# A change to a kernel

A Trainium2 kernel in raw Bass. Each change is traced through the code before it is run; then its result is given, and at the end why.

## The inputs

From the reference program:

~~~python
D_MODEL = 1024
BATCH = 1
SEQ = 128
DEPTH = 2
DEC_BATCH = 1
DEC_SEQ = 256
PAST_LEN = 128
GRID_W = 64
EPS = 1e-6
MLA_HEADS = 16
Q_RANK = 384
KV_RANK = 128
NOPE_DIM = 64
ROPE_DIM = 32
V_DIM = 64
ROPE_THETA = 10000.0
Q_BLOCK = 128
SSD_HEADS = 16
SSD_HEAD_DIM = 64
SSD_INNER = SSD_HEADS * SSD_HEAD_DIM
SSD_GROUPS = 2
SSD_STATE = 128
SSD_CONV_W = 5
SSD_CHUNK = 128
SSD_XBC = SSD_INNER + 2 * SSD_GROUPS * SSD_STATE
CONV_CH = 1024
CONV_W = 31
PEER_HEADS = 8
PEER_DQ = 256
N_KEYS = 128
N_EXPERTS = N_KEYS * N_KEYS
PEER_TOPK = 16
PEER_BLOCK = 128
N_BRANCH = 3
OFF_CQ = 0
OFF_CKV = OFF_CQ + Q_RANK
OFF_KR = OFF_CKV + KV_RANK
OFF_Z = OFF_KR + ROPE_DIM
OFF_XBC = OFF_Z + SSD_INNER
OFF_DT = OFF_XBC + SSD_XBC
OFF_GLU = OFF_DT + 2 * SSD_HEADS
N_IN = OFF_GLU + 2 * CONV_CH
kernel_name = "hybrid_mla_ssd_conv_peer_diffusion_step"
~~~

The reference program's inputs, by name, type and shape:

~~~text
x_prompt: float32 [1, 128, 1024]
x_sample: float32 [1, 256, 1024]
c: float32 [1, 1024]
cache_ckv: float32 [1, 2, 128, 128]
cache_krope: float32 [1, 2, 128, 32]
state_ssd_fwd: float32 [1, 2, 16, 64, 128]
state_ssd_bwd: float32 [1, 2, 16, 64, 128]
c_ctx: float32 [1024]
w_mod: float32 [2, 1024, 6144]
b_mod: float32 [2, 6144]
g_norm1: float32 [2, 1024]
g_norm2: float32 [2, 1024]
w_in: float32 [2, 1024, 5184]
w_gate: float32 [2, 1024, 3072]
b_gate: float32 [2, 3072]
g_q_norm: float32 [2, 384]
w_uq: float32 [2, 384, 1536]
g_kv_norm: float32 [2, 128]
w_ukv: float32 [2, 128, 2048]
w_attn_out: float32 [2, 1024, 1024]
ssd_conv_w: float32 [2, 5, 1536]
ssd_conv_b: float32 [2, 1536]
ssd_dt_bias: float32 [2, 2, 16]
ssd_a_log: float32 [2, 2, 16]
ssd_d: float32 [2, 16]
g_ssd_norm: float32 [2, 1024]
w_ssd_out: float32 [2, 1024, 1024]
cv_dw_w: float32 [2, 31, 1024]
cv_dw_b: float32 [2, 1024]
cv_ln_g: float32 [2, 1024]
cv_ln_b: float32 [2, 1024]
w_cv_pw2: float32 [2, 1024, 1024]
w_out: float32 [2, 1024, 1024]
w_peer_q: float32 [2, 1024, 2048]
peer_keys: float32 [2, 2, 128, 128]
peer_u: float32 [2, 16384, 1024]
peer_v: float32 [2, 16384, 1024]
g_final: float32 [1024]
~~~

## The kernel

This version passes the check below. Parts that the changes do not touch are left out, as marked.

~~~python
import math
from contextlib import ExitStack
import numpy as np
import concourse.bass as bass
from concourse import mybir
ALU = mybir.AluOpType
ACT = mybir.ActivationFunctionType
AX = mybir.AxisListType
F32 = mybir.dt.float32
U32 = mybir.dt.uint32
P = 128
D = 1024
# ... lines 13 to 15 left out
TOK = T * P
# ... lines 17 to 25 left out
PH, TOPK, NKEYS = 8, 16, 128
SLOTS = PH * TOPK
# ... lines 28 to 42 left out
BANKS = 8
class Groups:
    def __init__(self):
        self.names, self.by, self.banks, self.before = [], [], [], []
        self.rotation, self.turn, self.held = list(range(BANKS)), 0, {}
    def rotate(self, banks):
        self.rotation, self.turn = list(banks), 0
    def add(self, name, by):
        b = self.rotation[self.turn % len(self.rotation)]
        self.turn += 1
        self.names.append(name)
        self.by.append(by)
        self.banks.append(b)
        self.before.append(self.held.get(b))
        self.held[b] = name
    def number(self, name):
        return self.index[name]
    def close(self):
        self.index = {n: i for i, n in enumerate(self.names)}
        assert len(self.index) == len(self.names)
# ... lines 63 to 67 left out
    def bank(self, name):
        return self.banks[self.number(name)]
# ... lines 70 to 86 left out
SUMS = 4
# ... lines 88 to 103 left out
def ssd_order():
    units = [(t, d, g) for t, d in SSD_UNITS for g in range(SG)]
    for i in range(len(units) + 1):
# ... lines 107 to 109 left out
        if i in LATE_UNITS:
            yield "MOD", LATE_SSD[1 + LATE_UNITS.index(i)]
# ... lines 112 to 121 left out
    t, d, _ = u
# ... lines 123 to 127 left out
def plan():
    G = Groups()
# ... lines 130 to 137 left out
    for what, i in first_norm_order():
        if what == "mod":
# ... lines 140 to 177 left out
    for step, h in attention_order():
# ... lines 179 to 195 left out
    for step, u in ssd_order():
# ... lines 197 to 201 left out
        elif step not in ("AB0", "AB1"):
# ... lines 203 to 216 left out
    for step, i in front_order():
        if step == "OUT":
# ... lines 219 to 224 left out
            G.add(("pq0", i), "act")
            use(("big", W_PQ + i), ("pq0", i))
# ... lines 227 to 233 stand in the diff
                    G.add(("spread", 0, u, c), "act")
    acc = [G.held[b] for b in ACC]
    G.rotate(range(6))
    for step, t, i in expert_order():
        if step == "PQ":
            G.add(("pq", i), "act")
            use(queries_chunk(i), ("pq", i))
        if step == "PERM":
            G.add(("perm", t, i), "dve")
        if step == "SPREAD":
# ... lines 244 to 246 left out
        if step == "SCORES":
            G.add(("ps", t, i), "act")
# ... lines 249 to 252 left out
NB = SLOTS // BATCH
# ... lines 254 to 256 left out
OUT_LATER = [(1, 1), (0, 2), (1, 2)]
def front_order():
    for h, t in OUT_FIRST:
        yield "OUT", (h, t)
    yield "N2", 0
    yield "PQ0", 0
    yield "PS", 0
# ... lines 264 to 287 stand in the diff
    for n, (r, q, a) in enumerate(gather_order(t)):
        if at.get(a) is None or quads[at[a]] != (r, a):
# ... lines 290 to 295 left out
def spread_of(t):
    quads, first, last = spreads(t)
    out = []
# ... lines 299 to 306 stand in the diff
ROW_C, ROW_G, ROW_E, ROW_S = 10, 11, 12, 13
ROWS = 14
# ... lines 309 to 312 left out
while len(ROW_OF) < T * SLOTS:
    ROW_OF += [0, 1, 6, 7, 2, 3, 8, 9, 4, 5, ROW_C]
ROW_OF = ROW_OF[:T * SLOTS - 10] + [9, ROW_C, 4, 5, 6, 7, 0, 1, ROW_E, ROW_C]
def last_batch(k, tiles=T):
    return max(n for n in range(tiles * SLOTS) if ROW_OF[n] == k) // BATCH
def use_before(own):
    return max((n for n in range(own) if ROW_OF[n] == ROW_OF[own]), default=None)
def expert_order():
    m = 0
# ... lines 322 to 333 stand in the diff
                return own * b / (FIRST_TODO - 1)
            if t == 0:
                return own + (total - own) * (b + 1 - FIRST_TODO) / (NB - 2 - FIRST_TODO)
            return total * (b + 1) / (NB - 4)
        for b in range(NB):
            yield "DOTS", t, b
            us = tuple(u for u in range(len(quads)) if first[u] // BATCH == b + 1)
            if us:
                yield "SPREAD", t, us
            for _ in range(QUERIES[b] if t == 0 and b < len(QUERIES) else 0):
                yield "PQ", None, QUERY_ORDER[m]
                m += 1
            if b == NB - 1 and t < T - 1:
                yield "SPREAD", t + 1, (0, 1)
            yield "SUM", t, b
            if b == NB - 1 and t < T - 1:
                yield "SPREAD", t + 1, (2, 3)
            while done < total and done < due(b):
                yield todo[done]
                done += 1
        yield "OUT", t, None
def gelu_first():
    held = []
    for step, t, i in expert_order():
        if step == "PQ":
            held.append((step, t, i))
            continue
        yield step, t, i
        if step == "SUM":
            yield from held
            held = []
    assert not held
# ... lines 366 to 382 left out
class Kernel:
    def __init__(self, nc, io):
        self.nc, self.io = nc, io
        self.G, self.chunks, self.last, self.acc_before = plan()
        self.extra = self.chunks.index(("big", W_PQ + 1))
# ... lines 388 to 390 left out
        self.hn = nc.alloc_sbuf_tensor("hn", [P, T, D], F32)
# ... lines 392 to 394 left out
        self.pool_n = 30300
        self.ring0 = RING * CHUNK
        self.arena = nc.alloc_sbuf_tensor("arena", [P, self.ring0 + self.pool_n], F32)
        self.ps = [nc.alloc_psum_tensor(f"bank{b}", [P, 512], F32) for b in range(BANKS)]
# ... lines 399 to 409 left out
        self.S = Sems(nc, NAMES + [f"weights_landed{i}" for i in range(RING)] + [f"sums_landed{i}" for i in range(SUMS)])
        self.sums = nc.dram_tensor("sums_scratch", (2, 96, P), F32, kind="Internal").ap()
    def at(self, off, *shape):
        n = int(np.prod(shape))
        assert off + n <= self.pool_n, (off, shape)
        v = self.arena[:, self.ring0 + off:self.ring0 + off + n]
        if len(shape) == 2:
            v = v.rearrange("p (a b) -> p a b", a=shape[0])
        if len(shape) == 3:
            v = v.rearrange("p (a b c) -> p a b c", a=shape[0], b=shape[1])
        return v
# ... lines 421 to 427 stand in the diff
        return (RING if beside else self.turn(n) % RING) * CHUNK
    def turn(self, n):
# ... lines 430 to 433 left out
    def load_weights(self, sp, l, upto):
        io = self.io
        while self.loaded < min(upto, len(self.chunks)):
# ... lines 437 to 442 left out
            if r >= RING:
                old = next(i for i in range(n) if i != self.extra and self.turn(i) == r - RING)
# ... lines 445 to 461 left out
    def wait_weights(self, pe, chunk):
        n = self.chunks.index(chunk)
# ... lines 464 to 472 left out
    def bank(self, name):
        return self.ps[self.G.bank(name)]
    def wait_bank(self, pe, name):
        assert self.G.names[self.pe_at] == name, (self.G.names[self.pe_at], name)
        self.pe_at += 1
        old = self.G.reused(name)
        if old is not None:
            self.wait_taken(pe, old)
    def wait_taken(self, eng, name):
        by, n = self.G.taken(name)
        eng.wait_ge(self.S[by + "_took"], n)
# ... lines 484 to 487 left out
    def took(self, ins, name):
        by, n = self.G.taken(name)
        self.takes[by] += 1
        assert self.takes[by] == n, (name, self.takes[by], n)
        ins.then_inc(self.S[by + "_took"], 1)
NAMES = ["perm_in", "masks","psum_full", "act_took", "dve_took", "norm_took", "dve_step", "act_step", "pool_step", "loads", "loads2",
# ... lines 494 to 497 left out
         "soft_in", "soft_exp", "x_out", "routed", "dot_done", "gelu_done", "z_ready", "v_done", "spread_ready", "acc_taken", "pads",
         "ctx_loads", "c_landed", "silu_c", "skip_ready", "extra_weights_landed", "norm_rows", "gate_loads", "early_open", "rstd_ready", "mod_done",
         "bias_landed", "mod_biased", "lat_var", "dta_ready", "key_loads", "sums_inverse", "weights_normal", "part_sums", "sums_stored", "decays_in", "gates_ready", "squares"]
def modulate_and_norm(K, l):
    nc, S, io = K.nc, K.S, K.io
# ... lines 503 to 508 left out
    K.dve_steps = steps
    with nc.Block() as block:
# ... lines 511 to 543 left out
        def _(pe):
            if l == 0:
                pe.wait_ge(S["silu_c"], 1)
            for what, i in first_norm_order():
                if what == "mod":
                    modulation_pe(K, pe, i)
                else:
# ... lines 551 to 554 left out
                    for k in range(4):
                        f = (4 * c + k) * P
                        mm = nc.tensor.transpose(K.bank(("n1", t, c))[:, k * P:(k + 1) * P], K.hn[:, t, f:f + P], K.ident)
# ... lines 558 to 565 left out
        def _(dve):
# ... lines 567 to 569 left out
            for t in range(T):
                nc.vector.tensor_scalar(K.hn[:, t, :], K.x[:, t, :], K.st[:, 3 + t:4 + t], None, ALU.mult).then_inc(S["h_ready"], 1)
# ... lines 572 to 604 left out
class LateModulation:
    def __init__(self, K, r, bias, gain):
        self.K, self.r, self.bias, self.gain = K, r, bias, gain
# ... lines 608 to 611 left out
        K = self.K
# ... lines 613 to 620 left out
        K = self.K
# ... lines 622 to 624 left out
        K = self.K
# ... lines 626 to 632 left out
    def finish(self, pool, n):
        K = self.K
        K.wait_taken(pool, ("mod", n))
        pool.wait_ge(K.S["bias_landed"], 16 * sum(1 + self.scales(i) for i in range(FIRST, n + 1)))
# ... lines 637 to 645 left out
def norm_act_stats(K, act, sq, which, before=0):
    nc, S = K.nc, K.S
# ... lines 648 to 655 left out
def norm_stats_dve(K, dve, which, before=0):
    nc, S = K.nc, K.S
# ... lines 658 to 664 left out
    nc, S = K.nc, K.S
# ... lines 666 to 671 left out
def norm2_act_take(K, act, tiles):
    for t in tiles:
        for c in range(2):
            name = ("n2", t, c)
            K.wait_full(act, name)
            K.took(K.nc.scalar.copy(K.hT[:, 4 * c:4 * c + 4, t * P:(t + 1) * P],
# ... lines 678 to 689 left out
def tokens(t, pad):
    a = [0, P + pad, 2 * P + pad][t]
    return slice(a, a + P)
def taps(K, dve, dst, src, wcol, bcol, width, length, m, done, ms):
    nc, S = K.nc, K.S
    before = {}
    for k in range(width):
        for j in ms:
# ... lines 698 to 702 left out
            elif bcol is None:
# ... lines 704 to 715 left out
def long_convolution(K, dve):
    uin, first = K.at(A_UIN, KD, UIN), K.at(A_CONV, 2, UOUT)
    rows = [first[:, 0, :], first[:, 1, :]] + conv_rows(K)[2:]
    for ms in CONV_PAIRS:
        K.wait_taken(dve, ("a", ms[1]))
        if ms[0]:
            dve.wait_ge(K.S["u_conv_done"], ms[0])
        yield from taps(K, dve, rows, uin, V_UW, V_UB, CW, UOUT, KD, "u_conv_done", ms)
CONV_GATE, CONV_LATENT, CONV_SCALE, CONV_XBC = 17, 56, 14, 10
def rope(K, dve, src, dst, scratch, heads, t, done=None):
    nc, S, steps = K.nc, K.S, K.dve_steps
    C = K.C[:, C_RC + 32 * (t - 1):C_RC + 32 * t].rearrange("p (a b n) -> p a b n", a=2, b=2)
    Z = K.C[:, C_RS + 32 * (t - 1):C_RS + 32 * t].rearrange("p (a b n) -> p a b n", a=2, b=2)
    for b in range(2):
        for a in range(2):
            s0 = src[:, :, 16 * a + 8 * (1 - b):16 * a + 8 * (1 - b) + 8]
            o0 = scratch[:, :, 16 * a + 8 * b:16 * a + 8 * b + 8]
            z0 = Z[:, a, b, :].unsqueeze(1).to_broadcast([P, heads, 8])
            n = steps(nc.vector.tensor_tensor(o0, s0, z0, ALU.mult))
    cc = K.C[:, C_RC + 32 * (t - 1):C_RC + 32 * t].unsqueeze(1).to_broadcast([P, heads, ROPE])
# ... lines 736 to 745 left out
def project_in(K, l):
    nc, S, io = K.nc, K.S, K.io
# ... lines 748 to 755 left out
    with nc.Block() as block:
        @block.sync
        def _(sp):
            K.load_weights(sp, l, K.chunks.index(("big", W_Z + 1)) + 4)
# ... lines 760 to 799 left out
        def _(act):
# ... lines 801 to 805 left out
            for t in range(T):
                K.wait_full(act, ("cqkv", t))
                K.took(nc.scalar.copy(cqkv[:, t, :], K.bank(("cqkv", t))[:, :]), ("cqkv", t))
# ... lines 809 to 814 left out
            for t in range(T):
                K.wait_full(act, ("krdt", t))
                K.took(nc.scalar.copy(krdt[:, t, :], K.bank(("krdt", t))[:, 0:64]), ("krdt", t))
# ... lines 818 to 824 left out
            for m in range(XC):
# ... lines 826 to 829 left out
                nc.scalar.copy(xin[:, m % 6, 2:2 + P], b[:, 0:P])
                K.took(nc.scalar.copy(xin[:, m % 6, 4 + P:4 + 3 * P], b[:, P:3 * P]), ("xbc", m))
# ... lines 832 to 841 left out
        def _(dve):
            conv = long_convolution(K, dve)
            def convolve(n):
                for _ in range(n):
                    next(conv)
# ... lines 847 to 888 left out
def attention(K, l):
    nc, S, io = K.nc, K.S, K.io
# ... lines 891 to 904 left out
    sm = K.at(off + 15496, 2, 4)
# ... lines 906 to 909 left out
    with nc.Block() as block:
# ... lines 911 to 931 left out
        def _(act):
# ... lines 933 to 950 left out
            for step, h in attention_order():
# ... lines 952 to 956 left out
                if step == "SB":
# ... lines 958 to 960 left out
                    pieces = [("SA", 0, P, 0), ("SA", P, 512, 1), ("SB", 0, TOK, 2)]
# ... lines 962 to 1069 left out
        def _(dve):
# ... lines 1071 to 1089 left out
            for step, h in attention_order():
                b = None if step == "NM" else K.bank((step, h))
                if step == "NM":
                    K.wait_taken(dve, ("SB", h))
                    nc.vector.reciprocal(sm[:, h % 2, 0:3], sm[:, h % 2, 0:3]).then_inc(S["sums_inverse"], 1)
# ... lines 1095 to 1122 left out
def ssd(K, l):
    nc, S, io = K.nc, K.S, K.io
# ... lines 1125 to 1138 left out
    sm = off + 14592
# ... lines 1140 to 1145 left out
    def heads(a, u):
# ... lines 1147 to 1154 left out
    with nc.Block() as block:
        @block.gpsimd
        def _(pool):
            late.finish(pool, LATE_SSD[0])
            n_xw = skips = 0
            for step, u in ssd_order():
# ... lines 1161 to 1165 left out
                i = units.index(u)
# ... lines 1167 to 1192 left out
        def _(sp):
            def modulation(n):
                if n < LATE_SSD[-2]:
                    K.load_weights(sp, l, K.chunks.index(("big", W_MOD + max(n + 1, LATE_SSD[2]))) + 1)
                late.store(sp, n)
                late.load_bias(sp, l, n + 1)
                if n >= LATE_SSD[-2]:
                    K.load_weights(sp, l, K.chunks.index(("big", W_MOD + n + 1)) + 1)
# ... lines 1201 to 1212 left out
        def _(act):
# ... lines 1214 to 1220 left out
            K.took(nc.scalar.copy(sumsT, K.bank(("cumT", 0))[0:96, 0:2 * P].rearrange("p (d n) -> p d n", d=2)), ("cumT", 0))
# ... lines 1222 to 1227 left out
            for t in range(T):
                for c in range(2):
                    K.wait_full(act, ("xs", t, c))
                    K.took(nc.scalar.copy(xs[:, t, c * 512:(c + 1) * 512], K.bank(("xs", t, c))[:, :]), ("xs", t, c))
            for g in range(SG):
                K.wait_full(act, ("bt", g))
                K.took(nc.scalar.copy(bt[:, :, g * SN:(g + 1) * SN],
# ... lines 1235 to 1243 left out
            for k in range(2 * len(units) + 1):
                i = k // 2
                if k < 2 * len(units):
# ... lines 1247 to 1249 left out
                    for j in range(4):
                        c = 32 * t + 16 * d + 8 * g + 4 * (k % 2) + j
                        part = seg[i % SUMS][:, k % 2, j * P:(j + 1) * P]
                        ins = nc.scalar.activation(part, part, ACT.Relu, scale=-1.0, bias=acum[:, c:c + 1])
                    ins.then_inc(S["decays_in"], 1)
                if k >= 1:
                    act.wait_ge(S["decays_in"], k)
                    part = seg[(k - 1) // 2 % SUMS][:, (k - 1) % 2, :]
                    nc.scalar.activation(part, part, ACT.Exp, scale=-1.0).then_inc(S["exp_seg"], 1)
                if k % 2 and i - 1 in LATE_UNITS:
                    late.take(act, LATE_SSD[1 + LATE_UNITS.index(i - 1)])
# ... lines 1261 to 1263 left out
                for m in GATES_BEFORE.get(i - 2, ()) if k % 2 else ():
                    K.wait_full(act, ("gate", 0, 0, m))
                    K.took(nc.scalar.copy(early[:, m, :], K.bank(("gate", 0, 0, m))[:, 0:TOK]), ("gate", 0, 0, m))
            late.take(act, LATE_SSD[-1])
        @block.tensor
        def _(pe):
# ... lines 1270 to 1303 left out
            for step, u in ssd_order():
# ... lines 1305 to 1311 left out
                i = units.index(u)
# ... lines 1313 to 1337 left out
        def _(dve):
# ... lines 1339 to 1371 left out
            for step, u in ssd_order():
# ... lines 1373 to 1375 left out
                i = units.index(u)
# ... lines 1377 to 1423 left out
def branches(K, l):
    nc, S, io = K.nc, K.S, K.io
# ... lines 1426 to 1428 left out
    oT = K.hn[:, :, :].rearrange("p t n -> p (t n)").rearrange("p (k n) -> p k n", k=KD)
# ... lines 1430 to 1446 left out
    with nc.Block() as block:
# ... lines 1448 to 1454 left out
        def _(sp):
            for n in LATE_BRANCHES:
                K.load_weights(sp, l, K.chunks.index(("big", W_MOD + n)) + 4)
                late.store(sp, n)
            K.load_weights(sp, l, K.chunks.index(("big", W_BR + 4)) + 1)
# ... lines 1460 to 1462 left out
            K.load_weights(sp, l, K.chunks.index(("big", W_BR + 11)) + 1)
# ... lines 1464 to 1470 left out
            K.load_weights(sp, l, K.chunks.index(("big", W_PQ)) + 1)
        @block.scalar
        def _(act):
# ... lines 1474 to 1479 left out
            for i, (br, h, m) in enumerate(BRANCH_ORDER):
# ... lines 1481 to 1514 left out
        def _(pe):
            for n in LATE_BRANCHES:
                modulation_pe(K, pe, n)
            for br, h, m in BRANCH_ORDER:
# ... lines 1519 to 1524 left out
                for what, name, src in (("g", ("gate", br, h, m), K.hT), ("o", ("br", br, h, m), srcs[br])):
                    if what == "g" and (br, h) == (0, 0):
                        continue
                    if what == "o" and h == 0 and m == 0:
# ... lines 1529 to 1534 left out
                    branch_pe(K, pe, name, W_BR + 4 * br + 2 * h + (what == "o"), src)
                if (br, h, m) in LN_AFTER:
                    name = (LN_AFTER[br, h, m], 0)
                    K.wait_bank(pe, name)
                    parts = sums[:2] if name[0] == "mu" else sums[2:]
                    pe.wait_ge(S["part_sums"], 2 if name[0] == "mu" else 3)
                    for part in parts:
                        mm = nc.tensor.matmul(K.bank(name)[:, 0:UOUT], K.ones, part, start=part is parts[0], stop=part is parts[-1])
                    K.full(mm)
        @block.vector
        def _(dve):
            for i, (br, h, m) in enumerate(BRANCH_ORDER):
# ... lines 1547 to 1554 left out
                if (br, h, m) in LN_AFTER:
# ... lines 1556 to 1559 left out
                    for part, rows in ((0, ucs[0]), (1, ucs[1])) if LN_AFTER[br, h, m] == "mu" else ((2, squ),):
                        nc.vector.tensor_reduce(sums[part], rows.rearrange("p k n -> p n k"), AX.X, ALU.add)\
# ... lines 1562 to 1599 left out
def experts(K, l):
    nc, S, io = K.nc, K.S, K.io
    o = B_ROUTE
    ei = K.at(o, 2, SLOTS).bitcast(U32)
    Z = K.at(o + 256, 2, BATCH, 60)
    gt = gate_rows(K)
    g2 = K.at(o + 768, 2, D)
# ... lines 1607 to 1613 stand in the diff
    sent = K.at(o + 6912, 3, 512)
    tmp = K.at(o + 9216, D)
    mrow, srow = norm2_rows(K)
    o2 = o + 19456
    v1 = K.at(o2, 16, TOPK)
    x1 = K.at(o2 + 256, 16, TOPK).bitcast(U32)
    f1 = K.at(o2 + 512, 16, TOPK)
    v2 = K.at(o2 + 768, PH, TOPK)
# ... lines 1622 to 1630 stand in the diff
    masks = K.at(o3 + 1040, 4)
    keys = K.at(o3 + 1056, 2, P)
# ... lines 1633 to 1638 stand in the diff
        a = K.place(("big", W_PQ + k // 2 - 1)) + k % 2 * 2 * D
        return K.arena[:, a:a + 2 * D]
    for n in range(T * SLOTS - BATCH, T * SLOTS) if l + 1 < DEPTH else ():
        assert ROW_OF[n] in spare or K.place(("big", W_PQ + ROW_OF[n] // 2 - 1)) >= AHEAD * CHUNK
    def landed(eng, t, n):
        own = t * SLOTS + n
# ... lines 1645 to 1647 left out
    with nc.Block() as block:
# ... lines 1649 to 1658 left out
        def _(pool):
# ... lines 1660 to 1662 left out
            for g in range(4):
                nc.gpsimd.memset(masks[32 * g:32 * g + 32, g:g + 1], 1.0).then_inc(S["masks"], 1)
            K.wait_taken(pool, ("out", *OUT_LATER[-1]))
# ... lines 1666 to 1673 stand in the diff
                    if old is None and k == ROW_G:
                        pool.wait_ge(S["x_added"], 6)
                    if old is None and k == ROW_C:
                        K.wait_full(pool, ("ps", 0, 3))
                    if old is None and 2 <= k < 6:
                        K.wait_full(pool, ("pq0", 1))
                    if old is None and 6 <= k < 10:
                        K.wait_full(pool, ("pq", 4 * (k // 2 - 3) + 3))
                    if k == ROW_E and t == T - 1:
                        K.wait_full(pool, ("ps", T - 1, 3))
                    if old is not None:
                        pool.wait_ge(S["v_done"], old // BATCH + 1)
                    nc.gpsimd.indirect_dma_start(row(k), None, io["experts"],
                                                 bass.IndirectOffsetOnAxis(ap=ei[:, t % 2, column(t, n):column(t, n) + 1], axis=0))\
                        .then_inc(K.gathered[k], 16)
        @block.scalar
# ... lines 1690 to 1696 stand in the diff
                                      K.bank(("pq0", c))[:, :].rearrange("p (k n) -> p k n", k=4)), ("pq0", c))
            def take_out(i):
                K.wait_full(act, ("out", *OUT_LATER[i]))
                K.took(nc.scalar.copy(sent[:, i, :], K.bank(("out", *OUT_LATER[i]))[:, :]), ("out", *OUT_LATER[i]))
            def deviation(t):
                act.wait_ge(S["stats_sq"], 6 + t)
                nc.scalar.activation(K.h2(t), K.x[:, t, :], ACT.Square, accum_out=st[:, 32 + t:33 + t]).then_inc(S["stats_sq"], 1)
                act.wait_ge(S["stats_sq"], 7 + t)
# ... lines 1705 to 1712 stand in the diff
                for c in range(2):
                    for u in us:
# ... lines 1715 to 1723 left out
                        K.took(nc.scalar.copy(spread_h[:, SPREAD_PLACES[place], c * 512:(c + 1) * 512], K.bank(name)[:, :]), name)
# ... lines 1725 to 1727 left out
            take_queries(0)
            take_scores(0, 0)
# ... lines 1730 to 1738 stand in the diff
            deviation(1)
            act.wait_ge(S["x_added"], 6)
# ... lines 1741 to 1744 left out
            for step, t, i in gelu_first():
                b = i
                if step == "PQ":
                    K.wait_full(act, ("pq", i))
                    if i == 0:
                        act.wait_ge(S["v_done"], last_batch(ROW_E, 1) + 1)
                    K.took(nc.scalar.copy(qT1[:, i, :], K.bank(("pq", i))[:, 0:2 * P]), ("pq", i))
                if step == "GATES":
                    soft(t, i)
                if step == "SCORES":
                    act.wait_ge(S["routed"], 1 + t)
                    act.wait_ge(S["v_done"], last_batch(ROW_S) + 1)
                    if t > 1:
                        act.wait_ge(S["x_out"], t - 1)
                    take_scores(t, i)
                if step == "SPREAD":
# ... lines 1761 to 1768 left out
        def _(pe):
            def scores(t, c, ready=True):
                if ready:
                    K.wait_bank(pe, ("ps", t, c))
                for j in range(4):
                    m = 4 * c + j
                    q = qT1[:, m, (t - 1) * P:t * P] if t else qT0[:, m, :]
                    mm = nc.tensor.matmul(K.bank(("ps", t, c))[:, j * P:(j + 1) * P], q, keys[:, m % 2, :], start=True, stop=True)
                K.full(mm)
            def queries(c, js):
                wt = K.weights(("big", W_PQ + c), KD, 512)
                for j in js:
                    for k in range(KD):
                        mm = nc.tensor.matmul(K.bank(("pq0", c))[:, j * P:(j + 1) * P], wt[:, k, j * P:(j + 1) * P],
                                              K.hT[:, k, 0:P], start=k == 0, stop=k == KD - 1)
                if js[-1] == 3:
                    K.full(mm)
            def out(h, t):
                w = K.weights(("big", W_OUT + h), KD, 512)
                K.wait_weights(pe, ("big", W_OUT + h))
                K.wait_bank(pe, ("out", h, t))
                for k in range(KD):
# ... lines 1791 to 1805 stand in the diff
            def spread_out(t, us):
                quads = [spreads(t)[0][u] for u in us]
                assert len({a for _, a in quads}) == len(us)
                for c in range(2):
                    for u in us:
                        K.wait_bank(pe, ("spread", t, u, c))
                    for g in range(4):
                        for u, (r, a) in zip(us, quads):
                            rows, tok = slice(32 * a, 32 * a + 32), 32 * a + 4 * r + g
# ... lines 1815 to 1827 left out
            queries(0, (0, 1, 2, 3))
            K.wait_bank(pe, ("ps", 0, 0))
            K.wait_bank(pe, ("pq0", 1))
            K.wait_weights(pe, ("big", W_PQ + 1))
            queries(1, (0, 1))
            pe.wait_ge(S["key_loads"], 16)
            K.wait_taken(pe, ("pq0", 0))
            scores(0, 0, False)
            queries(1, (2, 3))
# ... lines 1837 to 1850 stand in the diff
            K.wait_bank(pe, ("pq0", 3))
            queries(3, (0, 1, 2, 3))
# ... lines 1853 to 1857 left out
            for step, t, i in expert_order():
                if step == "PQ":
# ... lines 1860 to 1873 left out
                if step == "PERM":
                    permute(t, i)
                if step == "SPREAD":
                    spread_out(t, i)
                if step == "SUM":
# ... lines 1879 to 1886 left out
                    for c in range(2):
                        for a in range(BATCH):
                            n = BATCH * i + a
                            r = gather_order(t)[n][0]
                            rw = row(ROW_OF[t * SLOTS + n])
                            mm = nc.tensor.matmul(K.ps[ACC[c]][32 * a:32 * a + 32, :], Z[:, j % 2, a, 28 - 4 * r:60 - 4 * r],
# ... lines 1893 to 1895 left out
        def _(dve):
# ... lines 1897 to 1907 left out
            def added_later(i):
                h, t = OUT_LATER[i]
# ... lines 1910 to 1919 left out
            def top16(src, vals, idx, ms):
                for m in ms:
                    k = steps(nc.vector.max(out=vals[:, m, 0:8], in_=src[:, m - ms[0], :]))
                dve.wait_ge(S["dve_step"], k)
                yield
                for m in ms:
                    k = steps(nc.vector.max_index(idx[:, m, 0:8], vals[:, m, 0:8], src[:, m - ms[0], :]))
                dve.wait_ge(S["dve_step"], k)
                yield
                for m in ms:
                    k = steps(nc.vector.match_replace(out=src[:, m - ms[0], :], in_to_replace=vals[:, m, 0:8],
                                                      in_values=src[:, m - ms[0], :], imm_value=NEG))
                dve.wait_ge(S["dve_step"], k)
                yield
                for m in ms:
                    k = steps(nc.vector.max(out=vals[:, m, 8:16], in_=src[:, m - ms[0], :]))
                dve.wait_ge(S["dve_step"], k)
                yield
                for m in ms:
                    k = steps(nc.vector.max_index(idx[:, m, 8:16], vals[:, m, 8:16], src[:, m - ms[0], :]))
                dve.wait_ge(S["dve_step"], k)
            def chosen(hot, places, ids, out, heads):
                n = len(heads) * TOPK
                a = heads[0] * TOPK
                iota = K.C[:, C_IOTA:C_IOTA + TOPK].unsqueeze(1).to_broadcast([P, n, TOPK])
                some = hot[:, :, :]
                k = steps(nc.vector.tensor_tensor(some, places[:, a:a + n].unsqueeze(2).to_broadcast([P, n, TOPK]), iota,
                                                  ALU.is_equal))
                dve.wait_ge(S["dve_step"], k)
                for h in heads:
                    hv = hot[:, h * TOPK - a:(h + 1) * TOPK - a, :]
# ... lines 1951 to 1974 stand in the diff
                        k = steps(nc.vector.tensor_tensor(
                            cand[:, h - heads[0], :].rearrange("p (a b) -> p a b", a=TOPK),
                            v1[:, 2 * h, :].unsqueeze(2).to_broadcast([P, TOPK, TOPK]),
                            v1[:, 2 * h + 1, :].unsqueeze(1).to_broadcast([P, TOPK, TOPK]), ALU.add))
                    dve.wait_ge(S["dve_step"], k)
                    for n, _ in enumerate(top16(cand, v2, x2, heads)):
                        if n % 2:
                            yield
                    nc.vector.tensor_tensor(ex[:, hs, :], v2[:, hs, :], v2[:, hs, 0:1].to_broadcast([P, len(heads), TOPK]),
                                            ALU.subtract).then_inc(S["soft_in"], 1)
# ... lines 1985 to 1992 left out
                    chosen(hot, hf, f1, e1, heads)
                    chosen(hot, lf, f1[:, 1:16, :], e2, heads)
                    k = steps(nc.vector.scalar_tensor_tensor(out=e1[:, a:e], in0=e1[:, a:e], scalar=float(NKEYS), in1=e2[:, a:e],
                                                             op0=ALU.mult, op1=ALU.add))
                    dve.wait_ge(S["dve_step"], k)
                    k = steps(nc.vector.tensor_scalar(e1[:, a:e], e1[:, a:e], K.row[:, R_BASE:R_BASE + 1], None, ALU.add))
                    dve.wait_ge(S["dve_step"], k)
# ... lines 2000 to 2006 stand in the diff
                k = steps(nc.vector.reciprocal(sm[:, hs], sm[:, hs]))
                dve.wait_ge(S["dve_step"], k)
                nc.vector.tensor_tensor(ex[:, hs, :], ex[:, hs, :], sm[:, hs].unsqueeze(2).to_broadcast([P, n, TOPK]),
                                        ALU.mult).then_inc(S["perm_in"], 1)
            def permuted(t, part):
                name = ("perm", t, part)
# ... lines 2013 to 2019 stand in the diff
                for r in range(8):
                    k = steps(nc.vector.tensor_copy(dst[:, r], src[0][:, r]))
                dve.wait_ge(S["dve_step"], k)
                dve.sem_inc(S["routed"], 1)
                dst = gpm[:, t % 2, n:n + w, :].rearrange("p (r q a) m -> p r q a m", r=8, a=4)
                for r in range(8):
                    for q in range(e - a):
                        ins = nc.vector.tensor_tensor(dst[:, r, q], src[1][:, r, q].unsqueeze(2).to_broadcast([P, 4, 4]),
                                                      masks.unsqueeze(1).to_broadcast([P, 4, 4]), ALU.mult)
                        if (r, q) != (7, e - a - 1):
                            steps(ins)
                K.took(ins, name)
                K.wait_taken(dve, name)
            dve.wait_ge(S["loads3"], 16)
            added(0)
            added(1)
            dve.wait_ge(S["norm_rows"], 32)
# ... lines 2037 to 2046 stand in the diff
                inverse(t)
                norm_apply_dve(K, dve, mrow, srow, (t,))
            pieces = None
            for step, t, i in expert_order():
                if step == "GATES":
                    for _ in pieces:
                        assert False
                    gates(t, i)
# ... lines 2055 to 2061 stand in the diff
                if step == "DOTS":
                    for a in range(BATCH):
                        n = BATCH * i + a
                        j = t * NB + i
                        u = spread_of(t)[n]
                        n_use = sum(len(spreads(x)[0]) for x in range(t)) + u
# ... lines 2068 to 2071 left out
                        U_rows = row(ROW_OF[t * SLOTS + n])[:, 0:D]
# ... lines 2073 to 2090 left out
                if step == "OUT":
                    dve.wait_ge(S["gate_loads"], 16)
                    dve.wait_ge(S["v_done"], (t + 1) * NB)
                    for c in range(2):
                        cs = slice(c * 512, (c + 1) * 512)
                        ins = nc.vector.tensor_tensor(tmp[:, cs], K.ps[ACC[c]][:, :], g2[:, min(t, 1), cs], ALU.mult)
# ... lines 2097 to 2104 left out
def spread_places():
    ends, out = [0] * NH, []
    for t in range(T):
        quads, first, last = spreads(t)
        for u in range(len(quads)):
            k = min(range(NH), key=lambda i: ends[i])
            assert ends[k] <= t * SLOTS + first[u] // BATCH * BATCH
            out.append((k, ends[k]))
            ends[k] = t * SLOTS + last[u] + 1
    return out
def trunk_kernel(nc, io):
    K = Kernel(nc, io)
    S = K.S
    for l in range(DEPTH):
        K.layer, K.loaded, K.pe_at, K.takes = l, 0, 0, {"act": 0, "dve": 0, "norm": 0}
# ... lines 2120 to 2129 left out
    nc, S, io = K.nc, K.S, K.io
# ... lines 2131 to 2133 left out
    K.dve_steps = Steps(S["dve_step"])
# ... lines 2135 to 2152 left out
def kernel(**a):
    import concourse.bacc as _bacc
    from concourse.bass_utils import run_bass_kernel_spmd as _run
# ... lines 2156 to 2161 left out
    OKR, OZ, OX, ODT, OG = 512, 544, 1568, 3104, 3136
    w_in = a["w_in"]
    glu = big(w_in, slice(OG, OG + 2 * D))
    parts = [big(a["w_mod"], slice(None)), big(w_in, slice(0, 512)), big(w_in, slice(OZ, OZ + D)),
             big(w_in, slice(OX, OX + XC * P)), glu[:, 2:3], glu[:, 0:1], glu[:, 3:4], glu[:, 1:2]]
    gate = big(a["w_gate"], slice(None))
    for b, name in enumerate(("w_attn_out", "w_ssd_out", "w_cv_pw2")):
        w = big(a[name], slice(None))
        for h in range(2):
            parts += [gate[:, 2 * b + h:2 * b + h + 1], w[:, h:h + 1]]
    parts += [big(a["w_out"], slice(None)), big(a["w_peer_q"], slice(None))]
    w_big = np.concatenate(parts, axis=1)
# ... lines 2174 to 2193 left out
    for t in range(2):
        tok = t * P + i
        for ax, pos in enumerate((tok // 64, tok % 64)):
# ... lines 2197 to 2201 left out
    consts[:, C_IOTA:C_IOTA + TOPK] = np.arange(TOPK)
# ... lines 2203 to 2232 left out
~~~

## The check

Each version is built for the chip and then run in the instruction-level simulator with its race detector on. The run must end, and the outputs must be finite and agree with the reference within bounds. A version can fail by a data race, a semaphore race, a deadlock, NaN or inf, wrong values, a read of memory that it has not written, or a refusal by the build. The simulator fills memory that was never written with NaN and refuses most reads of bytes that still belong to an earlier tile.

## Change 1, to the kernel above

~~~diff
--- before.py
+++ after.py
@@ -227,7 +227,7 @@
         if step == "PS":
             G.add(("ps", 0, i), "act")
         if step == "PERM":
-            G.add(("perm", 0, 0), "dve")
+            G.add(("perm", 0, i), "dve")
         if step == "SPREAD":
             for c in range(2):
                 for u in i:
@@ -264,24 +264,32 @@
     yield "PQ0", 1
     yield "PS", 1
     yield "SPREAD", (0, 1, 2, 3)
-    for h, t in OUT_LATER:
+    yield "OUT", OUT_LATER[0]
+    yield "PERM", PARTS[0][1]
+    for h, t in OUT_LATER[1:]:
         yield "OUT", (h, t)
-    yield "PERM", 0
     yield "PQ0", 2
     yield "PS", 2
     yield "PQ0", 3
     yield "PS", 3
     yield "N2", 1
     yield "N2", 2
+PARTS = [(0, (0,)), (0, (1,)), (0, (2, 3)), (1, (0, 1, 2, 3)), (2, (0, 1, 2, 3))]
+PART_PIECES = 10
+def rounds(part):
+    return [part] if len(part) < 4 else [part[:2], part[2:]]
+def rounds_before(i):
+    return sum(len(rounds(part)) for _, part in PARTS[:i])
 def gather_order(t):
     out = []
-    for qs in [(0, 1), (2, 3)] if t == 0 else [(0, 1, 2, 3)]:
+    for qs in [part for x, part in PARTS if x == t]:
         turn = [(r, q) for r in range(8) for q in qs]
         out += [(*turn[(b + a) % len(turn)], a) for b in range(len(turn)) for a in range(4)]
     return out
 def column(t, n):
     r, q, a = gather_order(t)[n]
-    return 64 * (q // 2) + 8 * r + 4 * (q % 2) + a if t == 0 else 16 * r + 4 * q + a
+    qs = next(part for x, part in PARTS if x == t and q in part)
+    return 32 * qs[0] + 4 * len(qs) * r + 4 * (q - qs[0]) + a
 def spreads(t):
     quads, first, last = [], [], []
     at = {}
@@ -299,8 +307,6 @@
     for n, (r, q, a) in enumerate(gather_order(t)):
         out.append(max(u for u in range(len(quads)) if quads[u] == (r, a) and first[u] <= n))
     return out
-PARTS = [(0, 0), (0, 1), (1, None), (2, None)]
-PART_PIECES = 10
 QUERIES = (1, 1, 2, 1, 2, 1, 2, 1, 2, 1, 1, 1)
 QUERY_ORDER = [8, 9, 10, 11, 12, 13, 14, 15, 0, 1, 2, 3, 4, 5, 6, 7]
 FIRST_TODO = len(QUERIES)
@@ -322,12 +328,16 @@
     for t in range(T):
         quads, first, last = spreads(t)
         assert [u for u in range(len(quads)) if first[u] < BATCH] == [0, 1, 2, 3]
-        placing = ["GATES", "PERM", "REST", "PLACE"]
-        todo = [("PIECE", 0, 1)] * PART_PIECES + [(what, 0, 1) for what in placing if what != "REST"] if t == 0 else []
+        placing = ["GATES", "PERM", "PLACE"]
+        todo = []
+        for x, part in PARTS[1:] if t == 0 else ():
+            if x == t:
+                todo += [("PIECE", t, part)] * PART_PIECES + [(what, t, part) for what in placing]
         own = len(todo)
         if t < T - 1:
             todo += [("SCORES", t + 1, c) for c in range(4)]
-            todo += [("PIECE", t + 1, None)] * (2 * PART_PIECES) + [(what, t + 1, None) for what in placing]
+            part = next(part for x, part in PARTS if x == t + 1)
+            todo += [("PIECE", t + 1, part)] * (2 * PART_PIECES) + [(what, t + 1, part) for what in placing]
         total, done = len(todo), 0
         def due(b):
             if t == 0 and b < FIRST_TODO:
@@ -421,7 +431,7 @@
     def late_rows(self):
         return [self.at(self.pool_n - 1536 + 512 * i, 512)[0:2, :] for i in range(3)]
     def h2(self, t):
-        return self.at(25600, D) if t == 0 else self.hn[:, t, :]
+        return self.at(25352, D) if t == 0 else self.hn[:, t, :]
     def place(self, chunk):
         n = self.chunks.index(chunk)
         beside = n == self.extra or (self.layer and n == RING)
@@ -1607,7 +1617,7 @@
     assert last_batch(ROW_G) < G_BATCHES
     qT0 = K.at(o + 2816, 16, P)
     qT1 = K.at(o + 4864, 16, 2 * P)
-    part_space = [[K.at(K.pool_n - 2 * D, D), K.hn[:, 0, :]]] + [[K.at(o + 9216, D), K.at(o + 10240, D)]] * 2
+    first_scores = [K.at(K.pool_n - 2 * D, 512), K.at(27688, 512), K.hn[:, 0, 0:512], K.hn[:, 0, 512:D]]
     spread_h = K.at(o + 13312, NH, D)
     merged = K.at(A_FREE, KD, TOK)
     gated = K.at(A_FREE + 3072, 2, 512)
@@ -1622,9 +1632,9 @@
     x2 = K.at(o2 + 896, PH, TOPK).bitcast(U32)
     hi, lo = K.at(o2 + 1024, SLOTS).bitcast(U32), K.at(o2 + 1152, SLOTS).bitcast(U32)
     hf, lf = K.at(o2 + 1280, SLOTS), K.at(o2 + 1408, SLOTS)
-    e1, e2 = K.at(o2 + 1536, SLOTS), K.at(o2 + 1664, SLOTS)
-    ex, sm = K.at(o2 + 1792, PH, TOPK), K.at(o2 + 1920, PH)
-    o3 = 26624
+    e1, e2 = K.at(o2 + 1536, SLOTS), K.at(o2 + 1024, SLOTS)
+    ex, sm = K.at(o2 + 1664, PH, TOPK), K.at(o2 + 1792, PH)
+    o3 = 26376
     gpm = K.at(o3, 2, SLOTS, 4)
     dots = K.at(o3 + 1024, 2, BATCH)
     gel = K.at(o3 + 1032, 2, BATCH)
@@ -1633,6 +1643,10 @@
     spare = {0: K.at(o + 11264, 2 * D), 1: K.at(K.pool_n - 2 * D, 2 * D), ROW_C: K.at(o + 2816, 2 * D),
              ROW_G: K.at(o + 768, 2 * D), ROW_E: K.at(o + 4864, 2 * D), ROW_S: K.at(o + 9216, 2 * D)}
     st = K.st
+    def score_space(t, qs):
+        if t == 0:
+            return first_scores[qs[0]] if len(qs) == 1 else K.hn[:, 0, :]
+        return K.at(o + 9216 + 512 * qs[0], 512 * len(qs))
     def row(k):
         if k in spare:
             return spare[k]
@@ -1666,8 +1680,9 @@
             pool.wait_ge(S["x_added"], 3)
             for t in range(T):
                 for n in range(SLOTS):
-                    if n == 0 or (t, n) == (0, SLOTS // 2):
-                        pool.wait_ge(S["routed"], 1 + PARTS.index((t, (1 if n else 0) if t == 0 else None)))
+                    for i, (x, part) in enumerate(PARTS):
+                        if x == t and n == 32 * part[0]:
+                            pool.wait_ge(S["routed"], 1 + i)
                     own = t * SLOTS + n
                     k = ROW_OF[own]
                     old = use_before(own)
@@ -1690,7 +1705,7 @@
         def _(act):
             def take_scores(t, c):
                 K.wait_full(act, ("ps", t, c))
-                K.took(nc.scalar.copy(part_space[t][c // 2][:, c % 2 * 512:(c % 2 + 1) * 512], K.bank(("ps", t, c))[:, :]), ("ps", t, c))
+                K.took(nc.scalar.copy(score_space(t, (c,)), K.bank(("ps", t, c))[:, :]), ("ps", t, c))
             def take_queries(c):
                 K.wait_full(act, ("pq0", c))
                 K.took(nc.scalar.copy(qT0[:, 4 * c:4 * c + 4, :],
@@ -1705,8 +1720,8 @@
                 nc.scalar.activation(st[:, 35 + t:36 + t], st[:, 32 + t:33 + t], ACT.Sqrt, scale=1.0 / D, bias=K.eps)\
                     .then_inc(S["stats_sqrt"], 1)
             def soft(t, i):
-                act.wait_ge(S["soft_in"], 2 * t + (2 if i is None else i + 1))
-                some = ex if i is None else ex[:, 4 * i:4 * i + 4, :]
+                act.wait_ge(S["soft_in"], rounds_before(PARTS.index((t, i)) + 1))
+                some = ex[:, 2 * i[0]:2 * i[-1] + 2, :]
                 nc.scalar.activation(some, some, ACT.Exp).then_inc(S["soft_exp"], 1)
             def take_spread(t, us):
                 before = sum(len(spreads(x)[0]) for x in range(t))
@@ -1730,9 +1745,9 @@
             take_queries(1)
             take_scores(0, 1)
             take_spread(0, (0, 1, 2, 3))
+            soft(*PARTS[0])
             for i in range(3):
                 take_out(i)
-            soft(0, 0)
             take_queries(2)
             take_scores(0, 2)
             act.wait_ge(S["x_added"], 4)
@@ -1791,15 +1806,14 @@
                     mm = nc.tensor.matmul(K.bank(("out", h, t))[:, :], merged[:, k, t * P:(t + 1) * P], w[:, k, :],
                                           start=k == 0, stop=k == KD - 1)
                 K.full(mm)
-            def permute(t, i, ready=True):
+            def permute(t, i):
                 name = ("perm", t, i)
-                if ready:
-                    K.wait_bank(pe, name)
+                K.wait_bank(pe, name)
                 pe.wait_ge(S["perm_in"], 1 + PARTS.index((t, i)))
                 for v, src in enumerate((e1, ex.rearrange("p a b -> p (a b)"))):
                     for g in range(4):
                         sel = K.ident.rearrange("p (n g) -> p g n", g=4)[:, g, :]
-                        for q in range(4) if i is None else (2 * i, 2 * i + 1):
+                        for q in i:
                             mm = nc.tensor.matmul(K.bank(name)[32 * g:32 * g + 32, v * P + 32 * q:v * P + 32 * q + 32],
                                                   src[:, 32 * q:32 * q + 32], sel, start=True, stop=True)
                 K.full(mm)
@@ -1837,14 +1851,13 @@
             K.wait_taken(pe, ("pq0", 1))
             scores(0, 1)
             spread_out(0, (0, 1, 2, 3))
-            for h, t in OUT_LATER:
+            out(*OUT_LATER[0])
+            permute(*PARTS[0])
+            for h, t in OUT_LATER[1:]:
                 out(h, t)
             K.wait_weights(pe, ("big", W_PQ + 2))
-            K.wait_bank(pe, ("perm", 0, 0))
             K.wait_bank(pe, ("pq0", 2))
-            queries(2, (0, 1))
-            permute(0, 0, False)
-            queries(2, (2, 3))
+            queries(2, (0, 1, 2, 3))
             K.wait_taken(pe, ("pq0", 2))
             scores(0, 2)
             K.wait_weights(pe, ("big", W_PQ + 3))
@@ -1951,24 +1964,19 @@
                     k = steps(nc.vector.tensor_tensor(hv, hv, ids[:, 2 * h, :].unsqueeze(1).to_broadcast([P, TOPK, TOPK]), ALU.mult))
                 dve.wait_ge(S["dve_step"], k)
                 dve.wait_ge(S["dve_step"], steps(nc.vector.tensor_reduce(out[:, a:a + n], some, AX.X, ALU.add)))
-            def route(t, parts):
-                for part in parts:
-                    space = part_space[t][part]
-                    sv = space.rearrange("p (m n) -> p m n", m=8)
-                    cand = space.rearrange("p (h n) -> p h n", h=4)
+            def route(t, some):
+                for qs in rounds(some):
+                    space = score_space(t, qs)
+                    sv = space.rearrange("p (m n) -> p m n", m=4 * len(qs))
+                    cand = space.rearrange("p (h n) -> p h n", h=2 * len(qs))
                     hot = space.rearrange("p (n a) -> p n a", a=TOPK)
-                    ms = slice(8 * part, 8 * part + 8)
-                    if (t, part) == (0, 0):
-                        for c in range(2):
-                            K.wait_taken(dve, ("ps", t, c))
-                            yield from top16(sv[:, 4 * c:4 * c + 4, :], v1, x1, range(4 * c, 4 * c + 4))
-                            yield
-                    else:
-                        K.wait_taken(dve, ("ps", t, 2 * part + 1))
-                        yield from top16(sv, v1, x1, range(8 * part, 8 * part + 8))
+                    ms = slice(4 * qs[0], 4 * qs[-1] + 4)
+                    K.wait_taken(dve, ("ps", t, qs[-1]))
+                    yield from top16(sv, v1, x1, range(ms.start, ms.stop))
+                    yield
                     dve.wait_ge(S["dve_step"], steps(nc.vector.tensor_copy(f1[:, ms, :], x1[:, ms, :])))
                     yield
-                    heads = range(4 * part, 4 * part + 4)
+                    heads = range(2 * qs[0], 2 * qs[-1] + 2)
                     a, e = heads[0] * TOPK, (heads[-1] + 1) * TOPK
                     hs = slice(heads[0], heads[-1] + 1)
                     for h in heads:
@@ -2000,7 +2008,7 @@
                     yield
             def gates(t, part):
                 dve.wait_ge(S["soft_exp"], 1 + PARTS.index((t, part)))
-                hs = slice(0, PH) if part is None else slice(4 * part, 4 * part + 4)
+                hs = slice(2 * part[0], 2 * part[-1] + 2)
                 n = hs.stop - hs.start
                 k = steps(nc.vector.tensor_reduce(sm[:, hs], ex[:, hs, :], AX.X, ALU.add))
                 dve.wait_ge(S["dve_step"], k)
@@ -2013,7 +2021,7 @@
                 b = K.bank(name)
                 K.wait_full(dve, name)
                 dve.wait_ge(S["masks"], 6)
-                a, e = (0, 4) if part is None else (2 * part, 2 * part + 2)
+                a, e = part[0], part[-1] + 1
                 n, w = 32 * a, 32 * (e - a)
                 src = [b[:, v * P + n:v * P + n + w].rearrange("p (q a r) -> p r q a", a=4, r=8) for v in range(2)]
                 dst = ei[:, t % 2, n:n + w].rearrange("p (r q a) -> p r q a", r=8, a=4)
@@ -2037,10 +2045,10 @@
             inverse(0)
             norm_apply_dve(K, dve, mrow, srow, (0,))
             added(2)
-            for _ in route(0, (0,)):
+            for _ in route(*PARTS[0]):
                 pass
-            gates(0, 0)
-            permuted(0, 0)
+            gates(*PARTS[0])
+            permuted(*PARTS[0])
             for i in range(3):
                 added_later(i)
             for t in (1, 2):
@@ -2055,7 +2063,7 @@
                     pieces = None
                 if step == "PIECE":
                     if pieces is None:
-                        pieces = route(t, (1,) if t == 0 else (0, 1))
+                        pieces = route(t, i)
                     next(pieces, None)
                 if step == "PLACE":
                     permuted(t, i)
~~~

### Trace

1. Hunks in order.
 - `plan`: the front group becomes `("perm", 0, i)`.
 - `front_order`: PERM moves between the first and second OUT_LATER. `PARTS` becomes five tuples. `gather_order` and `column` follow it.
 - `expert_order`: `todo` for t=0 gets two parts. "REST" goes.
 - `h2(0)` moves from 25600 to 25352, and `o3` from 26624 to 26376.
 - `part_space` becomes `first_scores` and `score_space`.
 - `e2` moves onto `hi`. `ex` and `sm` move down 128.
 - Pool waits `routed` per part. ACT `soft` counts rounds and moves ahead of `take_out`.
 - PE `permute` takes quad tuples and moves. `queries(2, ...)` is whole again.
 - DVE `route`, `gates` and `permuted` take tuples.

2. Arena. `h2(0)` covers 25352..26376 and `o3` starts at 26376. `gpm` ends at 27400, `dots`/`gel` at 27416, `masks` covers 27416..27420, `keys` 27432..27688. `first_scores[1]` covers 27688..28200, and `first_scores[0]` covers 28252..28764 (30300-2048). These do not overlap. `sm` ends at o+19456+1800. That is 25352 if B_ROUTE is 4096; its value is left out, and the old layout only bounds it at 4216. The growth is in place, with no larger total.

3. Is `e2` on `hi` a clobber? `hi` feeds `hf` (the copy is in left-out lines), and the printed consumer is `chosen(hot, hf, f1, e1, heads)`. `e2` is first written by the last reduce of the second `chosen`. The first `chosen` ends with a `dve_step` wait, and reads `hf`, not `hi`. Rounds use separate columns a:e. The alias holds.

4. Row 1's spare covers 28252..30300 and overlaps `first_scores[0]`. Its first gather follows pool's `routed` >= 1, which follows `permuted(*PARTS[0])` on DVE, after every `route` step waited on `dve_step`. `first_scores[1]`, still live then, lies below 28252. Chunks 2 and 3 stay in `hn[:, 0, :]` as two adjacent halves, which `score_space(0, (2, 3))` reads whole.

5. Shapes. For (0,): 512 columns, 4 score rows of 128, 2 heads of 256, hot 32x16. For (2,3): 1024, 8 rows, 4 heads. For t>=1 the rounds (0,1) and (2,3) take o+9216 and o+10240. `column`: (0,) gives 4r+a, (1,) 32+4r+a, (2,3) 64+8r+4(q-2)+a, t>=1 16r+4q+a. `permuted` lays out `(r q a)` at 32·part[0] with q=1, 2 or 4, which agrees.

6. `soft_in` is incremented once per round, so totals by part are 1,2,3,5,7; `rounds_before(index+1)` gives the same. `soft_exp`, `perm_in` and `routed` go once per part, 1..5, and `1 + PARTS.index` matches. Pool's waits fall at n=0, 32, 64 for t=0 and n=0 for t=1, 2.

7. Unchanged: `act.wait_ge(S["routed"], 1 + t)` before `take_scores`. For t=1 it now means 2, before part (0,(2,3)) is placed; for t=2 it means 3, before t=1's part. Does ACT overwrite live scores? At t=1 the target is o+9216.., which no t=0 part uses as scores; `routed` 2 also lies after `added_later` on DVE, and the ROW_S wait on `v_done` remains. At t=2 the target is t=1's own space. The next line is `if t > 1: act.wait_ge(S["x_out"], t - 1)`. t=1's pieces and PLACE are in t=0's `todo`, exhausted before `yield "OUT", t, None`, so `x_out` 1 comes from work behind DVE's OUT for t=0, which follows the route and its step waits. The weaker number is covered.

8. Does placement come before its gathers? own = 2·(10+3) = 26, FIRST_TODO = 12. due(6) = 14.2, so 15 items are done after batch 6 and PLACE of (0,(1,)), item 13, is in. Slot 32 is batch 8. due(11) = 26, so (2,3) is placed after batch 11; slot 64 is batch 16. SCORES for t=1 start at batch 12, after the 16 queries (QUERIES sums to 16). No waiting circle arises.

9. Spreads. Under (0,), lane a of batch b uses r=(b+a)%8, so all four lanes change every batch: a SPREAD of four u, eight groups on six banks. Can PE stall for ever? PE waits four banks per c; at c=1 two reuse c=0 banks, which ACT must take. ACT waits for a free place, at worst DOTS of the batch before, which precedes this SPREAD on DVE. `spread_places`: batch b ends at 4b+1..4b+4, and the next batch needs at most 4b+4, so its assertion holds even at four places. The `K.full` lines are left out; the wait loop stands inside `for c`, which fits a per-c signal.

10. Front order. PE waits out0, perm, out1, out2, pq0 2, as `front_order` adds them. ACT: spreads, `soft`, outs. `soft` needs DVE `route` only, which needs `ps 0 0`, already taken. `perm_in` then follows, DVE takes perm, and then does `added_later`. Moving `soft` forward waits for nothing behind it on ACT. The ACT-taken groups keep their order, so `took`'s assertion stands.

11. Pieces. `route` yields 4+1+1+2 before `soft_in`, plus a final one: 9, and any in left-out lines after `soft_in`. The old non-first path yielded 8 plus those. GATES asserts nothing is left after 10 calls a round, so one hidden yield fits and two would trip the build. The lines are left out, so the printed text shows no violation.

12. Reuse across parts. `e1` and `ex` columns 32q are read by `permute`, and `permuted` waits for the full group before t=1's route rewrites columns 0..64. `sent` is read by DVE before `x_added` 6, which ACT waits for before `qT1` is copied over it.

13. The riskiest new access is ACT's t=2 score copy under the lowered `routed` meaning, closed by `act.wait_ge(S["x_out"], t - 1)`. The remaining doubts are the hidden yield count and the eight-group spreads. No printed line yields a failure, so the forecast is a pass.

Verdict before the run: it passes the check (chance of passing: 77 in 100).

### Result

The version deadlocked.

~~~text
DeadlockException: Deadlock detected!
simulate(): machine quiescent with 9 timeline(s) still parked — deadlock:
  Core 0: PE waits for DVE, DVE waits for ACT, ACT waits for PE.
  Core 0: PE is stuck at I-8379 (EventSemaphore, just before kernel.py:1829): dve_took (Sem124) is 121 and must be >= 122. DVE I-11108 (TensorTensor, kernel.py:2035) would add 1, but comes 20 instructions after I-11086, where DVE is stuck; 128 more instructions would add to it.
  Core 0: DVE is stuck at I-11086 (EventSemaphore, just before kernel.py:2093): gelu_done (Sem170) is 6 and must be >= 7. ACT I-6664 (Activation, kernel.py:1782) would add 1, but comes 6 instructions after I-6655, where ACT is stuck; 185 more instructions would add to it.
  Core 0: ACT is stuck at I-6655 (TensorCopy, kernel.py:1739): psum_full (Sem122) is 373 and must be >= 374. PE I-8392 (Matmult, kernel.py:1829) would add 1, but comes 13 instructions after I-8379, where PE is stuck; 954 more instructions would add to it.
  Core 0: SP is stuck at I-4864 (DMACopy, kernel.py:1668): v_done (Sem172) is 6 and must be >= 11. PE I-8424 (Matmult, kernel.py:1905) would add 1, but comes 42 instructions after I-8379, where PE is stuck; 185 more instructions would add to it.
  Core 0: PL is stuck at I-5007 (EventSemaphore, just before kernel.py:1701): routed (Sem168) is 1 and must
~~~

## Trying a fix

PE waits for `dve_took` 122, which DVE's last multiply in `permuted` adds; DVE stands at `gelu_done` 7, batch 6; ACT waits for `psum_full` 374 in `take_spread`. With `own` 26, `due(5)` is 11.8, so twelve items go after batch 5, PERM of `(0, (1,))` last. PLACE, the thirteenth, waits for the end of batch 6. Between them stands batch 6's SPREAD. `PARTS` with `(0, (1,))` changes all four lanes each batch: eight groups on six banks, so the sixth needs PERM's bank. ACT needs that spread before its gelu, DVE that gelu before PLACE. A repair can let DVE take PERM before the next SPREAD. Tying PLACE to PERM in `expert_order` covers every part and every reader of that order; the later split at batches 28 and 29 goes too.

~~~diff
--- before.py
+++ after.py
@@ -359,5 +359,5 @@
             if b == NB - 1 and t < T - 1:
                 yield "SPREAD", t + 1, (2, 3)
-            while done < total and done < due(b):
+            while done < total and (done < due(b) or todo[done][0] == "PLACE"):
                 yield todo[done]
                 done += 1
~~~

PE issues PERM after SUM 5 and DVE takes it before DOTS 6, so the SPREAD finds its bank free or soon freed. PLACE waits for `permute`, which follows GATES, and for `masks`, already met by then, so no new circle arises. Earlier `routed` counts leave the row waits standing. A possible hidden fault is ACT's `last_batch(ROW_S)` wait at SCORES: the eight-group SPREAD of batch 13 now needs that bank before SUM 13, and the row list is left out. A pass is likelier. Chance of passing: 76 in 100.

The patched version passed the check.

The pass confirms that tying PLACE to PERM removes the deadlock; the patched version was not run on a chip. The patch cures the fault and keeps the five parts. It gives up the batch of other work between `permute` and `permuted`, also for the parts of t=1 and t=2, whose splits stood in the version before, which passed; the failed run stopped before it reached them. The eight groups that the try lays to `(0, (1,))` belong to `(0, (0,))`: they are for batch 7, the last of that part's eight. Both parts of one quad change all four lanes each batch. `due` could be mended instead. The `ROW_S` doubt was a guess at a left-out list; no deadlock came of it.

## Why change 1 failed

The rule, from code and message: an in-order stream must not wait for something that another engine can reach only after work queued behind that wait. Before the change PERM followed batch 10 and PLACE batch 11, but only four spread groups and one PQ came between, so six banks sufficed. A chip would hang too: the Trainium skill's debugging page names an unsatisfiable set of semaphore waits as a hang.

The trace in hindsight. Step 9 went wrong. It asked whether PE could stall and counted eight groups on six banks, but said "two reuse c=0 banks, which ACT must take", assuming that no DVE-taken group sat in the rotation. With PERM just before, the sixth spread group gets the perm bank and the seventh the first c=0 bank.

Step 8 computed due(6) and due(11), not due(5), and concluded "No waiting circle arises". It asked whether PLACE came before its gathers, not what stood between PERM and PLACE. The printed `expert_order` puts the SPREAD between PERM and PLACE, and `gelu_first` puts it before SUM. That DVE waits for the gelu before PLACE stands in left-out lines and is shown by the message. Step 13's forecast of a pass rested on steps 8 and 9 and was wrong with them.

Step 7's lowered `routed` count stands unchanged in the patched version, which passed. That bears out its claim that the weaker number is covered, as far as the check sees.

To carry over. When a change enlarges a group burst or shifts steps in a rotating PSUM schedule, place each PERM and its PLACE by batch, count the groups between them against the banks, and check that the engine releasing the reused bank does not depend on work queued behind the burst.
